# A change to a kernel

A Trainium2 kernel in Tile. Each change is traced through the code before it is run; then its result is given, and at the end why.

## The inputs

From the reference program:

~~~python
D_MODEL = 1024
BATCH = 1
SEQ = 512
DEPTH = 2
HEAD_DIM = 64
N_HEADS_FOX = 8
N_HEADS_MOBA = 8
MIX_WIDTH = (N_HEADS_FOX + N_HEADS_MOBA) * HEAD_DIM
FOX_QKV_W = 3 * N_HEADS_FOX * HEAD_DIM
MOBA_QKV_W = 3 * N_HEADS_MOBA * HEAD_DIM
EVEN_IN_W = FOX_QKV_W + N_HEADS_FOX + MOBA_QKV_W + MIX_WIDTH
Q_BLOCK = 128
MOBA_BLOCK = 256
MOBA_TOPK = 3
ROPE_THETA = 500000.0
ROT_DIM = HEAD_DIM // 4
CONV_WIDTH = 31
CONV_CH = D_MODEL
NORM_EPS = 1e-6
LN_EPS = 1e-5
kernel_name = "fox_moba_conformer_hybrid"
_drawn_inputs = setup_inputs
def setup_inputs(seed: int = 0) -> dict:
    key = jax.random.key(seed)
    ks = jax.random.split(key, 16)
    f32 = jnp.float32
    nrm = lambda k, shape, s: jax.random.normal(k, shape, f32) * s
    return {
        "x": jax.random.normal(ks[0], (BATCH, SEQ, D_MODEL), f32),
        "l0_norm": 1.0 + nrm(ks[1], (D_MODEL,), 0.02),
        "l0_w_in": nrm(ks[2], (D_MODEL, EVEN_IN_W), D_MODEL ** -0.5),
        "l0_b_f": jnp.linspace(2.0, 7.0, N_HEADS_FOX, dtype=f32) + nrm(ks[3], (N_HEADS_FOX,), 0.1),
        "l0_qn_fox": 1.0 + nrm(ks[4], (HEAD_DIM,), 0.02),
        "l0_kn_fox": 1.0 + nrm(ks[5], (HEAD_DIM,), 0.02),
        "l0_qn_moba": 1.0 + nrm(ks[6], (HEAD_DIM,), 0.02),
        "l0_kn_moba": 1.0 + nrm(ks[7], (HEAD_DIM,), 0.02),
        "l0_w_out": nrm(ks[8], (MIX_WIDTH, D_MODEL), MIX_WIDTH ** -0.5),
        "l1_norm": 1.0 + nrm(ks[9], (D_MODEL,), 0.02),
        "l1_w_in": nrm(ks[10], (D_MODEL, 3 * CONV_CH), D_MODEL ** -0.5),
        "l1_conv_w": nrm(ks[11], (CONV_WIDTH, 1, CONV_CH), CONV_WIDTH ** -0.5),
        "l1_conv_b": nrm(ks[12], (CONV_CH,), 0.02),
        "l1_ln_g": 1.0 + nrm(ks[13], (CONV_CH,), 0.02),
        "l1_ln_b": nrm(ks[14], (CONV_CH,), 0.02),
        "l1_w_out": nrm(ks[15], (CONV_CH, D_MODEL), CONV_CH ** -0.5),
    }
def setup_inputs(seed=0):
    import zlib
    import numpy as np
    out = dict(_drawn_inputs(seed))
    spreads = {}
    factors = {'l0_norm': 8.0,
     'l0_qn_fox': 8.0,
     'l0_kn_fox': 8.0,
     'l0_qn_moba': 8.0,
     'l0_kn_moba': 8.0,
     'l1_norm': 23.429,
     'l1_conv_b': 24.31,
     'l1_ln_g': 47.5,
     'l1_ln_b': 49.117}
    for name, (base, spread) in spreads.items():
        noise = np.random.default_rng([zlib.crc32(name.encode()), seed]).standard_normal(out[name].shape)
        drawn = base * np.exp(spread * noise) if base else spread * noise
        out[name] = __import__('jax').numpy.asarray(drawn.astype(out[name].dtype))
    for name, factor in factors.items():
        out[name] = (out[name] * factor).astype(out[name].dtype)
    return out
~~~

## The kernel

This version passes the check below.

~~~python
from contextlib import ExitStack
import concourse.bass as bass
import concourse.tile as tile
from concourse import mybir
from concourse._compat import with_exitstack
from concourse.masks import make_identity
F32 = mybir.dt.float32
F32R = mybir.dt.float32r
BF = mybir.dt.bfloat16
I32 = mybir.dt.int32
AF = mybir.ActivationFunctionType
ALU = mybir.AluOpType
AX = mybir.AxisListType
P = 128
S = 512
NT = S // P
D = 1024
KC = D // P
HD = 64
NH = 8
WIN0 = 4104
CONV = 31
NORM_EPS = 1e-6
LN_EPS = 1e-5
BIG = 1e30
WC = 256
WPAD = 260
POOLT = [11] * 8
DMAS = range(22, 34)
APARTS = 2
TMB = 5
NU = 3
def SPLIT_ENG(i, nc):
    if i in DMAS:
        return None
    return nc.gpsimd if (2 <= i < 16 and i % 2 == 0) or i in (17, 18, 19) else nc.vector
PB = 4
PTB = 4
STK = 1
HP = None
HP1 = None
WPARTS = 1
BK = (3, 2, 2)
PACE = (0.5, 0.7, 0.7, 0.5)
@with_exitstack
def tile_kernel(ctx: ExitStack, tc: tile.TileContext, x, l0_norm, l0_w_in, l0_b_f, l0_qn_fox,
                l0_kn_fox, l0_qn_moba, l0_kn_moba, l0_w_out, l1_norm, l1_w_in, l1_conv_w,
                l1_conv_b, l1_ln_g, l1_ln_b, l1_w_out, rope_tab, out):
    nc = tc.nc
    V, A, G, T, SY = nc.vector, nc.scalar, nc.gpsimd, nc.tensor, nc.sync
    xr = x.rearrange("b s d -> (b s) d")
    outr = out.rearrange("b s d -> (b s) d")
    consts = ctx.enter_context(tc.tile_pool(name="consts", bufs=1))
    main = ctx.enter_context(tc.tile_pool(name="main", bufs=1))
    small = ctx.enter_context(tc.tile_pool(name="small", bufs=4))
    dram = ctx.enter_context(tc.tile_pool(name="dram", bufs=1, space=bass.MemoryType.DRAM))
    ps = ctx.enter_context(tc.tile_pool(name="ps", bufs=1, space=bass.MemoryType.PSUM))
    def bank(tag, bufs):
        return ps.tile([P, 512], F32, tag=tag, name=tag, bufs=bufs)
    def mmbank():
        return bank("mm", BK[0])
    def tpbank():
        return bank("tp", BK[1])
    def sbank():
        return bank("s", BK[2])
    def bc_row(src, n, parts=P):
        return bass.AP(tensor=src.tensor, offset=src.offset, ap=[[0, parts], [1, n]])
    l1p = []
    def flat(pool, dt, tag, n, bufs, wide=WPAD):
        x = pool.tile([P, KC * wide], dt, tag=tag, name=tag, bufs=bufs)
        return x[:, :KC * n].rearrange("p (k n) -> p k n", k=KC)
    def load_w(src, row, c0, n, parts):
        st = flat(main, F32, "wst", n, 2)
        m = KC // parts
        for k in range(0, KC, m):
            ap = bass.AP(tensor=src.tensor, offset=src.offset + c0 + k * P * row,
                         ap=[[row, P], [row * P, m], [1, n]])
            SY.dma_start(st[:, k:k + m, :], ap)
        return st, n
    def split_w(w, ring, eng, parts):
        st, n = w
        if ring == "main":
            hi, lo = flat(main, F32R, "whi", n, 2), flat(main, F32R, "wlo", n, 2)
        else:
            hi, lo = (flat(l1p[0], F32R, "wx", n, 4, WC) for _ in range(2))
        m = KC // parts
        for k in range(0, KC, m):
            ks = slice(k, k + m)
            A.activation(hi[:, ks], st[:, ks], AF.Copy)
            if eng is None:
                A.activation(lo[:, ks], st[:, ks], AF.Copy, scale=-1.0)
            else:
                eng.tensor_tensor(lo[:, ks], st[:, ks], hi[:, ks].bitcast(F32), op=ALU.subtract)
        if eng is None:
            G.dma_start(lo.bitcast(F32), st, accum_op=ALU.add)
        return hi, lo
    def big(name, dt=F32):
        return main.tile([P, KC, S], dt, tag="big", name=name, bufs=3)
    attn = tc.tile_pool(name="attn", bufs=1)
    at = attn.__enter__()
    grow0 = at.tile([1, D], F32, tag="pt", name="grow0", bufs=PTB)
    SY.dma_start(grow0, bc_row(l0_norm, D, 1))
    xt = []
    for t in range(NT):
        xt.append(at.tile([P, D], F32, tag="qk", name="xt", bufs=4))
    def fetch_x(t):
        SY.dma_start(xt[t], xr[t * P:(t + 1) * P, :])
    FQ, FK, FV, MQ, MK, MV, GT = 0, 512, 1024, 1544, 2056, 2568, 3080
    wsrc = [(l0_w_in, WIN0, c, n) for c, n in (
        (MQ, WC), (MK, WC), (MV, WC), (MQ + WC, WC), (MK + WC, WC), (MV + WC, WC),
        (FV + 260, 260), (FQ, WC), (FK, WC), (FV, 260), (FQ + WC, WC), (FK + WC, WC),
        (GT, WC), (GT + WC, WC), (GT + 2 * WC, WC), (GT + 3 * WC, WC))]
    wsrc += [(l0_w_out, D, c * WC, WC) for c in range(4)]
    for c in range(4):
        wsrc += [(l1_w_in, 3 * D, c * WC, WC), (l1_w_in, 3 * D, D + c * WC, WC)]
    wsrc += [(l1_w_in, 3 * D, 2 * D + c * WC, WC) for c in range(4)]
    wsrc += [(l1_w_out, D, c * WC, WC) for c in range(4)]
    rings = ["main"] * 16 + ["main", "main", "x", "x"] * 3 + ["main", "main", "x", "x"] + ["main"] * 4
    raw, wts = {}, {}
    def fetch(i):
        if i < len(wsrc):
            raw[i] = load_w(*wsrc[i], 4 if i == 0 else 1)
    def split(i):
        if i < len(wsrc):
            wts[i] = split_w(raw.pop(i), rings[i], SPLIT_ENG(i, nc), APARTS if i in DMAS else 4 if i == 0 or 17 <= i < 24 else WPARTS)
    fetch_x(0)
    fetch(0)
    fetch_x(1)
    fetch_x(2)
    fetch_x(3)
    fetch(1)
    identf = consts.tile([P, P], F32, name="identf")
    make_identity(nc, identf)
    identb = consts.tile([P, P], BF, name="identb")
    V.tensor_copy(identb, identf)
    jp = at.tile([P, S], I32, tag="p", name="jp", bufs=PB)
    G.iota(jp, pattern=[[1, S]], base=0, channel_multiplier=-1)
    maskb = consts.tile([P, P], BF, name="maskb")
    V.tensor_scalar(maskb, jp[:, :P], 0.0, BIG, op0=ALU.is_gt, op1=ALU.mult)
    tri = consts.tile([P, S], F32, name="tri")
    V.tensor_scalar(tri, jp, 0.0, None, op0=ALU.is_ge)
    mhalf = consts.tile([P, 32], F32, name="mhalf")
    V.memset(mhalf, -0.5)
    grows = at.tile([4, 2, HD], F32, tag="sq", name="grows", bufs=2)
    for i, g in enumerate((l0_qn_fox, l0_kn_fox, l0_qn_moba, l0_kn_moba)):
        SY.dma_start(grows[i:i + 1], bass.AP(tensor=g.tensor, offset=g.offset,
                                             ap=[[0, 1], [0, 2], [1, HD]]))
    gains = consts.tile([P, 4], F32, name="gains")
    pgn = bank("o", 1)
    T.transpose(pgn[:, :4], grows.rearrange("g h d -> g (h d)"), identf[:4, :4])
    V.tensor_copy(gains, pgn[:, :4])
    rope = consts.tile([P, 2, NT, 16], F32, name="rope")
    SY.dma_start(rope, rope_tab)
    grope = consts.tile([P, 2, 16], F32, name="grope")
    for i, g in enumerate((l0_qn_moba, l0_kn_moba)):
        SY.dma_start(grope[:, i, :], bc_row(g, 16))
    bfb = consts.tile([P, NH], F32, name="bfb")
    SY.dma_start(bfb, bc_row(l0_b_f, NH))
    ropeA, ropeB = [], []
    for i in range(2):
        a = consts.tile([P, NT, 16], F32, name=f"ropeA{i}")
        G.tensor_tensor(a, rope[:, 0], grope[:, i, None, :].to_broadcast([P, NT, 16]), op=ALU.mult)
        b = consts.tile([P, NT, 16], F32, name=f"ropeB{i}")
        for h in range(2):
            o, s = slice(8 * h, 8 * h + 8), slice(8 - 8 * h, 16 - 8 * h)
            G.tensor_tensor(b[:, :, o], rope[:, 1, :, o],
                            grope[:, i, None, s].to_broadcast([P, NT, 8]), op=ALU.mult)
        ropeA.append(a)
        ropeB.append(b)
    for h in range(2):
        for i in (2, 3):
            V.memset(gains[h * HD:h * HD + 16, i:i + 1], 1.0)
    gsc = consts.tile([P, 4], F32, name="gsc")
    for i in range(4):
        V.tensor_scalar(gsc[:, i:i + 1], gains[:, i:i + 1], -0.125 if i % 2 == 0 else 1.0, None,
                        op0=ALU.mult)
    def rms_scale(xin, junk):
        ss = small.tile([P, 1], F32, tag="ss", name="ss")
        A.activation(junk, xin, AF.Square, accum_out=ss)
        return rms_rstd(ss)
    def rms_rstd(ss):
        v = small.tile([P, 1], F32, tag="vv", name="vv")
        V.tensor_scalar(v, ss, 1.0 / D, NORM_EPS, op0=ALU.mult, op1=ALU.add)
        r = small.tile([P, 1], F32, tag="rr", name="rr")
        G.tensor_tensor(r, v, mhalf[:, :1], op=ALU.pow)
        return r
    def to_channels(src, dhi, dlo, t):
        for half in range(2):
            pt = tpbank()
            for j in range(4):
                k = half * 4 + j
                T.transpose(pt[:, j * P:(j + 1) * P], src[:, k * P:(k + 1) * P], identf)
            ptv = pt.rearrange("p (k t) -> p k t", k=4)
            oh = dhi[:, half * 4:half * 4 + 4, t * P:(t + 1) * P]
            ol = dlo[:, half * 4:half * 4 + 4, t * P:(t + 1) * P]
            A.activation(oh, ptv, AF.Copy)
            V.tensor_tensor(ol, ptv, oh.bitcast(F32), op=ALU.subtract)
    ones1 = consts.tile([1, P], F32, name="ones1")
    V.memset(ones1, 1.0)
    def gain_rows(row):
        pg = [sbank(), sbank()]
        for h in range(2):
            T.matmul(pg[h], ones1, row[:, h * 512:h * 512 + 512], start=True, stop=True)
        return pg
    def scaled(dst, xin, r, pg):
        for h in range(2):
            cs = slice(h * 512, h * 512 + 512)
            V.scalar_tensor_tensor(dst[:, cs], xin[:, cs], r, pg[h], op0=ALU.mult, op1=ALU.mult)
    hhi, hlo = big("hhi", F32R), big("hlo", F32R)
    pg0 = gain_rows(grow0)
    for t in range(NT):
        hn = at.tile([P, D], F32, tag="v", name="hn", bufs=2)
        r = rms_scale(xt[t], hn)
        scaled(hn, xt[t], r, pg0)
        to_channels(hn, hhi, hlo, t)
        if t == 0:
            split(0)
    def tok_mm(po, n, ahi, alo, t, w):
        whi, wlo = w
        ts = slice(t * P, (t + 1) * P)
        for k in range(KC):
            T.matmul(po, ahi[:, k, ts], whi[:, k, :n], start=k == 0, stop=False)
            T.matmul(po, ahi[:, k, ts], wlo[:, k, :n], start=False, stop=False)
            T.matmul(po, alo[:, k, ts], whi[:, k, :n], start=False, stop=k == KC - 1)
    def ch_mm(po, ahi, alo, w, ct, c0=0, n=S):
        whi, wlo = w
        cs = slice(ct * P, (ct + 1) * P)
        for k in range(KC):
            a, b = ahi[:, k, c0:c0 + n], alo[:, k, c0:c0 + n]
            T.matmul(po, whi[:, k, cs], a, start=k == 0, stop=False)
            T.matmul(po, whi[:, k, cs], b, start=False, stop=False)
            T.matmul(po, wlo[:, k, cs], a, start=False, stop=k == KC - 1)
    qk = {}
    vt = {}
    zf = consts.tile([P, NT, NH], F32, name="zf")
    def qk_chunk(i, key, rope_i=None):
        w = wts.pop(i)
        raw_t = at.tile([P, NT, WC], F32, tag="qk", name="qk", bufs=4)
        ss = small.tile([P, NT, 4], F32, tag="ssq", name="ssq")
        for t in range(NT):
            po = mmbank()
            tok_mm(po[:, :WC], WC, hhi, hlo, t, w)
            A.activation(raw_t[:, t, :], po[:, :WC], AF.Copy)
            sq = at.tile([P, WC], F32, tag="sq", name="sq", bufs=2)
            A.activation(sq, po[:, :WC], AF.Square)
            V.reduce_sum(ss[:, t, :], sq.rearrange("p (h d) -> p h d", h=4), axis=AX.X)
            if t < NT - 1:
                yield
        v = small.tile([P, NT, 4], F32, tag="vq", name="vq")
        V.tensor_scalar(v, ss, 1.0 / HD, NORM_EPS, op0=ALU.mult, op1=ALU.add)
        r = small.tile([P, NT, 4], F32, tag="rq", name="rq")
        G.tensor_tensor(r, v, mhalf[:, :16].rearrange("p (t h) -> p t h", t=NT), op=ALU.pow)
        r4 = raw_t.rearrange("p t (h d) -> p t h d", h=4)
        V.tensor_tensor(r4, r4, r[:, :, :, None].to_broadcast([P, NT, 4, HD]), op=ALU.mult)
        if rope_i is not None:
            ta = at.tile([P, NT, 4, 16], F32, tag="ta", name="ta", bufs=1)
            tb = at.tile([P, NT, 4, 16], F32, tag="tb", name="tb", bufs=1)
            bcA = ropeA[rope_i][:, :, None, :].to_broadcast([P, NT, 4, 16])
            G.tensor_tensor(ta, r4[:, :, :, 0:16], bcA, op=ALU.mult)
            for h in range(2):
                o, s = slice(8 * h, 8 * h + 8), slice(8 - 8 * h, 16 - 8 * h)
                G.tensor_tensor(tb[:, :, :, o], r4[:, :, :, s],
                                ropeB[rope_i][:, :, None, o].to_broadcast([P, NT, 4, 8]),
                                op=ALU.mult)
            G.tensor_tensor(r4[:, :, :, 0:16], ta, tb, op=ALU.add)
        qk[key] = raw_t
        yield
    def v_chunk(i, grp, c, n):
        w = wts.pop(i)
        if grp not in vt:
            vt[grp] = at.tile([P, NT, 512], F32, tag="v", name="v", bufs=2)
        for t in range(NT):
            po = mmbank()
            tok_mm(po[:, :n], n, hhi, hlo, t, w)
            c0 = 0 if c == 0 else (260 if n == 260 else WC)
            m = min(n, 512 - c0)
            A.activation(vt[grp][:, t, c0:c0 + m], po[:, :m], AF.Copy)
            if m < n:
                V.tensor_copy(zf[:, t, :], po[:, m:n])
            if t == NT - 1 and n > m:
                forget()
            yield
    cdram = dram.tile([NH, S], F32, name="cdram")
    def forget():
        z = consts.tile([P, NT, NH], F32, name="fz")
        V.tensor_tensor(z, zf, bfb[:, None, :].to_broadcast([P, NT, NH]), op=ALU.add)
        na = consts.tile([P, NT, NH], F32, name="fna")
        V.scalar_tensor_tensor(na, z, -1.0, z, op0=ALU.mult, op1=ALU.min)
        e = consts.tile([P, NT, NH], F32, name="fe")
        A.activation(e, na, AF.Exp)
        u = consts.tile([P, NT, NH], F32, name="fu")
        V.tensor_scalar(u, e, 1.0, None, op0=ALU.add)
        ln = consts.tile([P, NT, NH], F32, name="fln")
        A.activation(ln, u, AF.Ln)
        d = consts.tile([P, NT, NH], F32, name="fd")
        V.scalar_tensor_tensor(d, u, -1.0, e, op0=ALU.add, op1=ALU.subtract)
        ru = consts.tile([P, NT, NH], F32, name="fru")
        V.reciprocal(ru, u)
        V.tensor_tensor(d, d, ru, op=ALU.mult)
        V.tensor_tensor(d, d, ln, op=ALU.subtract)
        lf = consts.tile([P, NT, NH], F32, name="lf")
        V.scalar_tensor_tensor(lf, z, 0.0, d, op0=ALU.min, op1=ALU.add)
        pc = bank("o", 1)
        for t in range(NT):
            T.matmul(pc[:NH, t * P:S], lf[:, t, :], tri[:, :S - t * P], start=t == 0,
                     stop=t == NT - 1, skip_group_check=True)
        ct = at.tile([NH, S], F32, tag="cb", name="ct", bufs=2)
        V.tensor_copy(ct, pc[:NH, :])
        SY.dma_start(cdram, ct)
    ot = big("ot")
    ev = [0]
    last_exp = [None]
    def stacks(grp, pr, gi):
        q = qk[grp, "q", pr // 2]
        k = qk[grp, "k", pr // 2]
        cs = slice((pr % 2) * P, (pr % 2) * P + P)
        out_ = {}
        pq = tpbank()
        for t in range(NT):
            T.transpose(pq[:, t * P:(t + 1) * P], q[:, t, cs], identf)
        gq = gsc[:, gi:gi + 1]
        gk = gsc[:, gi + 1:gi + 2]
        halves = (slice(0, HD), slice(HD, P))
        for h in range(2):
            n, o = halves[h], halves[1 - h]
            s = at.tile([P, S], F32R, tag=f"qs{h}", name=f"qs{h}", bufs=2)
            A.activation(s[n], pq[n], AF.Copy, scale=gq[n])
            V.scalar_tensor_tensor(s[o], pq[n], gq[n], s[n].bitcast(F32), op0=ALU.mult,
                                   op1=ALU.subtract)
            out_["q", h] = s
        pk = tpbank()
        for t in range(NT):
            T.transpose(pk[:, t * P:(t + 1) * P], k[:, t, cs], identf)
        kl = at.tile([P, S], F32R, tag="kl", name="kl", bufs=2)
        for h in range(2):
            n, o = halves[h], halves[1 - h]
            s = at.tile([P, S], F32R, tag=f"ks{h}", name=f"ks{h}", bufs=2)
            A.activation(s[n], pk[n], AF.Copy, scale=gk[n])
            A.activation(s[o], pk[n], AF.Copy, scale=gk[n])
            V.scalar_tensor_tensor(kl[n], pk[n], gk[n], s[n].bitcast(F32), op0=ALU.mult,
                                   op1=ALU.subtract)
            out_["k", h] = s
        out_["kl"] = kl
        return out_
    def tile_of(grp, t, h, st, cb, pt):
        n = slice(h * HD, (h + 1) * HD)
        ts = slice(t * P, (t + 1) * P)
        w = (t + 1) * P
        wm = max(w, 256)
        po = sbank()
        T.matmul(po[:, :wm], st["q", h][:, ts], st["k", h][:, :wm], start=True, stop=False,
                 skip_group_check=True)
        T.matmul(po[:, :wm], st["q", h][n, ts], st["kl"][n, :wm], start=False, stop=False,
                 skip_group_check=True)
        T.matmul(po[:, ts], identb, maskb, start=False, stop=True, skip_group_check=True)
        p = at.tile([P, S], F32, tag="p", name="p", bufs=PB)
        nm = small.tile([P, 1], F32, tag="nm", name="nm")
        if cb is not None:
            V.tensor_tensor_reduce(p[:, :w], po[:, :w], cb[:, :w], 1.0, 3e38, ALU.add, ALU.min, nm)
            src = p[:, :w]
        else:
            V.tensor_reduce(nm, po[:, :w], axis=AX.X, op=ALU.min)
            src = po[:, :w]
        sm = small.tile([P, 1], F32, tag="sm", name="sm")
        last_exp[0] = A.activation(p[:, :w], src, AF.Exp, bias=nm, scale=-1.0, accum_out=sm)
        r = small.tile([P, 1], F32, tag="rs", name="rs")
        V.reciprocal(r, sm)
        V.tensor_scalar(p[:, :w], p[:, :w], r, None, op0=ALU.mult)
        tp = tpbank()
        for j in range(t + 1):
            T.transpose(tp[:, j * P:(j + 1) * P], p[:, j * P:(j + 1) * P], identf)
        dst = pt[:, 0:t + 1, ts]
        srcv = tp[:, :w].rearrange("p (k q) -> p k q", q=P)
        ev[0] += 1
        if ev[0] % 2:
            A.activation(dst, srcv, AF.Copy)
        else:
            V.tensor_copy(dst, srcv)
    pairs = [("moba", 0, 2, 4), ("moba", 1, 2, 5), ("moba", 2, 2, 6), ("moba", 3, 2, 7),
             ("fox", 0, 0, 0), ("fox", 1, 0, 1), ("fox", 2, 0, 2), ("fox", 3, 0, 3)]
    sts = {}
    def attention():
        for i, (grp, pr, gi, slot) in enumerate(pairs):
            if i not in sts:
                advance(need_qk[i])
                sts[i] = stacks(grp, pr, gi)
            st = sts.pop(i)
            pts, cbs = [], []
            for h in range(2):
                pts.append(at.tile([P, NT, S], F32, tag="pt", name="pt", bufs=PTB))
                cb = None
                if grp == "fox":
                    hd = 2 * pr + h
                    cb = at.tile([P, S], F32, tag="cb", name="cb", bufs=2)
                    SY.dma_start(cb, cdram[hd:hd + 1, :].to_broadcast([P, S]))
                cbs.append(cb)
            for t in range(NT):
                for h in range(2):
                    tile_of(grp, t, h, st, cbs[h], pts[h])
                    yield
                if t == STK and i + 1 < len(pairs):
                    advance(need_qk[i + 1])
                    g2, p2, i2, _ = pairs[i + 1]
                    with tc.high_priority(HP):
                        sts[i + 1] = stacks(g2, p2, i2)
            advance(need_v[i])
            po = bank("o", 1)
            for kt in range(NT):
                for h in range(2):
                    hd = 2 * pr + h
                    T.matmul(po[h * HD:(h + 1) * HD, kt * P:],
                             vt[grp][:, kt, hd * HD:(hd + 1) * HD], pts[h][:, kt, kt * P:],
                             start=kt == 0, stop=kt == NT - 1, skip_group_check=True)
            A.activation(ot[:, slot, :], po, AF.Copy)
    graw = {}
    def gate_chunk(i, c):
        w = wts.pop(i)
        graw[c] = at.tile([P, 2, S], F32, tag="qk", name="graw", bufs=4)
        for ct in range(2):
            po = mmbank()
            ch_mm(po, hhi, hlo, w, ct)
            V.tensor_copy(graw[c][:, ct, :], po)
            yield
    def step(i, f, *a):
        fetch(i + 2)
        split(i + 1)
        f(i, *a)
    def dense():
        for i, f, a in ((0, qk_chunk, (("moba", "q", 0), 0)), (1, qk_chunk, (("moba", "k", 0), 1)),
                        (2, v_chunk, ("moba", 0, WC)),
                        (3, qk_chunk, (("moba", "q", 1), 0)), (4, qk_chunk, (("moba", "k", 1), 1)),
                        (5, v_chunk, ("moba", 1, WC)),
                        (6, v_chunk, ("fox", 1, 260)), (7, qk_chunk, (("fox", "q", 0),)),
                        (8, qk_chunk, (("fox", "k", 0),)), (9, v_chunk, ("fox", 0, 260)),
                        (10, qk_chunk, (("fox", "q", 1),)), (11, qk_chunk, (("fox", "k", 1),)),
                        (12, gate_chunk, (0,)), (13, gate_chunk, (1,)), (14, gate_chunk, (2,)),
                        (15, gate_chunk, (3,))):
            fetch(i + 2)
            split(i + 1)
            yield from f(i, *a)
    need_qk = (8, 8, 20, 20, 36, 36, 48, 48)
    need_v = (12, 12, 24, 24, 40, 40, 40, 40)
    dn, done = dense(), 0
    def advance(n):
        nonlocal done
        while done < min(n, 64):
            next(dn, None)
            done += 1
    att = attention()
    total = 0.0
    for tl in range(64):
        with tc.high_priority(HP):
            next(att)
        total = max(total, done) + PACE[tl // 16]
        advance(int(total))
    with tc.high_priority(HP):
        next(att, None)
    advance(10 ** 6)
    mhi, mlo = big("mhi", F32R), big("mlo", F32R)
    for k in range(KC):
        g = graw[k // 2][:, k % 2, :]
        with tc.issue_after(last_exp[0].ins):
            A.activation(g, g, AF.Silu)
        V.tensor_tensor(ot[:, k, :], ot[:, k, :], g, op=ALU.mult)
        A.activation(mhi[:, k, :], ot[:, k, :], AF.Copy)
        V.tensor_tensor(mlo[:, k, :], ot[:, k, :], mhi[:, k, :].bitcast(F32), op=ALU.subtract)
    attn.__exit__(None, None, None)
    l1 = ctx.enter_context(tc.tile_pool(name="l1", bufs=1))
    l1p.append(l1)
    grow1 = l1.tile([P, D], F32, name="grow1")
    SY.dma_start(grow1, bc_row(l1_norm, D))
    x1 = l1.tile([P, NT, D], F32, name="x1")
    for t in range(NT):
        SY.dma_start(x1[:, t, :], xr[t * P:(t + 1) * P, :])
    cwr = l1.tile([CONV, D], F32, tag="hn", name="cwr", bufs=1)
    SY.dma_start(cwr, l1_conv_w.rearrange("w o c -> (w o) c"))
    vrow = l1.tile([3 * KC, P], F32, name="vrow")
    for i, s in enumerate((l1_conv_b, l1_ln_g, l1_ln_b)):
        SY.dma_start(vrow[i * KC:(i + 1) * KC, :], s.rearrange("(k p) -> k p", p=P))
    cw = l1.tile([P, KC, 32], F32, name="cw")
    vecs = l1.tile([P, 3, KC], F32, name="vecs")
    pcw = sbank()
    for c in range(KC):
        T.transpose(pcw[:, c * 32:c * 32 + CONV], cwr[:, c * P:(c + 1) * P], identf[:CONV, :CONV])
    V.tensor_copy(cw[:, :, :CONV], pcw[:, :KC * 32].rearrange("p (k w) -> p k w", k=KC)[:, :, :CONV])
    pvc = sbank()
    T.transpose(pvc[:, :3 * KC], vrow, identf[:3 * KC, :3 * KC])
    V.tensor_copy(vecs.rearrange("p a b -> p (a b)"), pvc[:, :3 * KC])
    cbias, lng, lnb = vecs[:, 0, :], vecs[:, 1, :], vecs[:, 2, :]
    nhi, nlo = big("nhi", F32R), l1.tile([P, KC, S], F32R, name="nlo")
    ssp = l1.tile([P, NT, 4], F32, name="ssp")
    def out0(i, c, t):
        po = mmbank()
        tok_mm(po[:, :WC], WC, mhi, mlo, t, wts[i])
        xs = x1[:, t, c * WC:(c + 1) * WC]
        V.tensor_tensor(xs, po[:, :WC], xs, op=ALU.add)
        jk = l1.tile([P, WC], F32, tag="tm", name="jk", bufs=TMB)
        A.activation(jk, xs, AF.Square, accum_out=ssp[:, t, c:c + 1])
    def norm1(t):
        ss = small.tile([P, 1], F32, tag="ss", name="ss1")
        V.reduce_sum(ss, ssp[:, t, :], axis=AX.X)
        r = rms_rstd(ss)
        hn = l1.tile([P, D], F32, tag="hn", name="hn", bufs=1)
        V.scalar_tensor_tensor(hn, x1[:, t, :], r, grow1, op0=ALU.mult, op1=ALU.mult)
        to_channels(hn, nhi, nlo, t)
    PADL = 32
    OFF = PADL - (CONV - 1)
    ups = []
    for b in range(NU):
        u = l1.tile([P, PADL + S], F32, tag=f"u{b}", name=f"u{b}")
        V.memset(u[:, :PADL], 0.0)
        ups.append(u)
    stats = l1.tile([P, NT, KC, 6], F32, name="stats")
    def glu(ct, wv, wg, pv, pg, n0, n):
        u = ups[ct % NU]
        for c0 in range(n0, n0 + n, 256):
            ch_mm(pg[:, c0:c0 + 256], nhi, nlo, wg, ct % 2, c0, 256)
            ch_mm(pv[:, c0:c0 + 256], nhi, nlo, wv, ct % 2, c0, 256)
        sg = l1.tile([P, S], F32, tag="sg", name="sg", bufs=2)
        A.activation(sg[:, :n], pg[:, n0:n0 + n], AF.Sigmoid)
        V.tensor_tensor(u[:, PADL + n0:PADL + n0 + n], pv[:, n0:n0 + n], sg[:, :n], op=ALU.mult)
    def conv(ct, acc, pacc, n0, n):
        u = ups[ct % NU]
        nv = CONV - POOLT[ct]
        o = slice(n0, n0 + n)
        def tap(i):
            return u[:, OFF + i + n0:OFF + i + n0 + n], cw[:, ct, i:i + 1]
        v, w = tap(0)
        V.tensor_scalar(acc[:, o], v, w, cbias[:, ct:ct + 1], op0=ALU.mult, op1=ALU.add)
        v, w = tap(nv)
        A.activation(pacc[:, o], v, AF.Copy, scale=w)
        for i in range(1, nv):
            v, w = tap(i)
            V.scalar_tensor_tensor(acc[:, o], v, w, acc[:, o], op0=ALU.mult, op1=ALU.add)
        for i in range(nv + 1, CONV):
            tm = l1.tile([P, S], F32, tag="tm", name="tm", bufs=TMB)
            v, w = tap(i)
            A.activation(tm[:, :n], v, AF.Copy, scale=w)
            G.tensor_tensor(pacc[:, o], pacc[:, o], tm[:, :n], op=ALU.add)
        V.tensor_tensor(pacc[:, o], acc[:, o], pacc[:, o], op=ALU.add)
    def conv_out(ct, pacc):
        pt = tpbank()
        for t in range(NT):
            T.transpose(pt[:, t * P:(t + 1) * P], pacc[:, t * P:(t + 1) * P], identf)
        for t in range(NT):
            V.bn_stats(stats[:, t, ct, :], pt[:, t * P:(t + 1) * P])
        A.activation(ctok[:, :, ct * P:(ct + 1) * P], pt.rearrange("p (t c) -> p t c", t=NT), AF.Copy)
    def new_pacc():
        return l1.tile([P, S], F32, tag="pacc", name="pacc", bufs=2)
    nf, nsp = [18], [17]
    def ahead(n):
        while nsp[0] < n:
            split(nsp[0])
            nsp[0] += 1
            fetch(nf[0])
            nf[0] += 1
    ahead(18)
    for t in range(NT):
        out0(16, 0, t)
    ahead(20)
    for t in range(NT):
        out0(17, 1, t)
    ahead(22)
    HT = S // 2
    for t in range(NT):
        if t == 3:
            pv0, pg0 = mmbank(), mmbank()
            glu(0, wts[20], wts[21], pv0, pg0, 0, HT)
        out0(18, 2, t)
        out0(19, 3, t)
        with tc.high_priority(HP1):
            norm1(t)
    ctok = main.tile([P, NT, D], F32, tag="big", name="ctok", bufs=3)
    zs = big("zs")
    def z_chunk(i, c):
        w = wts.pop(i)
        for j in range(2):
            ct = 2 * c + j
            po = mmbank()
            ch_mm(po, nhi, nlo, w, j)
            A.activation(zs[:, ct, :], po, AF.Copy)
    ahead(24)
    accs = [sbank(), sbank()]
    paccs = [new_pacc(), new_pacc()]
    pv1, pg1 = mmbank(), bank("o", 1)
    glu(1, wts[20], wts[21], pv1, pg1, 0, HT)
    conv(0, accs[0], paccs[0], 0, HT)
    glu(0, wts[20], wts[21], pv0, pg0, HT, HT)
    conv(1, accs[1], paccs[1], 0, HT)
    glu(1, wts[20], wts[21], pv1, pg1, HT, HT)
    ahead(26)
    for ct in range(2):
        conv(ct, accs[ct], paccs[ct], HT, HT)
        conv_out(ct, paccs[ct])
    for c in range(1, 4):
        i = 20 + 2 * c
        for j in range(2):
            glu(2 * c + j, wts[i], wts[i + 1], mmbank(), mmbank(), 0, S)
        ahead(i + 6)
        for j in range(2):
            acc, pacc = sbank(), new_pacc()
            conv(2 * c + j, acc, pacc, 0, S)
            conv_out(2 * c + j, pacc)
    for c in range(4):
        z_chunk(28 + c, c)
        ahead(min(33 + c, 34))
    uhi = [l1.tile([P, KC, HT], F32R, tag="wx", name="uhi", bufs=4) for _ in range(2)]
    ulo = [l1.tile([P, KC, HT], F32R, tag="wx", name="ulo", bufs=4) for _ in range(2)]
    mv = l1.tile([P, NT, 2], F32, name="mv")
    for t in range(NT):
        V.bn_aggr(mv[:, t, :], stats[:, t, :, :])
    vv = l1.tile([P, NT], F32, name="lnv")
    V.tensor_scalar(vv, mv[:, :, 1], LN_EPS, None, op0=ALU.add)
    rs = l1.tile([P, NT], F32, name="lnr")
    G.tensor_tensor(rs, vv, mhalf[:, :NT], op=ALU.pow)
    for k in range(KC):
        A.activation(zs[:, k, :], zs[:, k, :], AF.Silu)
    for h in range(2):
        hs = slice(h * HT, h * HT + HT)
        for t in (2 * h, 2 * h + 1):
            V.tensor_scalar(ctok[:, t, :], ctok[:, t, :], mv[:, t, 0:1], rs[:, t:t + 1],
                            op0=ALU.subtract, op1=ALU.mult)
        for k in range(KC):
            pt = tpbank()
            for t in range(2):
                T.transpose(pt[:, t * P:(t + 1) * P], ctok[:, 2 * h + t, k * P:(k + 1) * P], identf)
            c = l1.tile([P, HT], F32, tag="c", name="c", bufs=3)
            A.activation(c, pt[:, :HT], AF.Silu, bias=lnb[:, k:k + 1], scale=lng[:, k:k + 1])
            V.tensor_tensor(c, c, zs[:, k, hs], op=ALU.mult)
            A.activation(uhi[h][:, k, :], c, AF.Copy)
            V.tensor_tensor(ulo[h][:, k, :], c, uhi[h][:, k, :].bitcast(F32), op=ALU.subtract)
    def out1_chunk(i, c):
        w = wts.pop(i)
        for t in range(NT):
            po = mmbank()
            tok_mm(po[:, :WC], WC, uhi[t // 2], ulo[t // 2], t % 2, w)
            xs = x1[:, t, c * WC:(c + 1) * WC]
            V.tensor_tensor(xs, po[:, :WC], xs, op=ALU.add)
            SY.dma_start(outr[t * P:(t + 1) * P, c * WC:(c + 1) * WC], xs)
    for c in range(4):
        out1_chunk(32 + c, c)
        ahead(min(36, 35 + c))
_INS = ["x", "l0_norm", "l0_w_in", "l0_b_f", "l0_qn_fox", "l0_kn_fox", "l0_qn_moba", "l0_kn_moba",
        "l0_w_out", "l1_norm", "l1_w_in", "l1_conv_w", "l1_conv_b", "l1_ln_g", "l1_ln_b", "l1_w_out"]
def _rope_table():
    import numpy as np
    inv = (500000.0 ** (-np.arange(8) / 8.0)).astype(np.float32)
    ang = (np.arange(S, dtype=np.float32)[:, None] * inv[None, :]).astype(np.float64)
    c, s = np.cos(ang), np.sin(ang)
    tab = np.stack([np.concatenate([c, c], 1), np.concatenate([-s, s], 1)])
    tab = tab.reshape(2, NT, P, 16).transpose(2, 0, 1, 3)
    return np.ascontiguousarray(tab.astype(np.float32))
def kernel(**inputs):
    import numpy as _np
    import concourse.bacc as _bacc
    import concourse.tile as _tile
    from concourse import mybir as _mybir
    from concourse.bass_utils import run_bass_kernel_spmd as _run
    nc = _bacc.Bacc("TRN2", target_bir_lowering=False, num_devices=1)
    arrays, args = {}, []
    host = {n: _np.ascontiguousarray(inputs[n]) for n in _INS}
    host["rope_tab"] = _rope_table()
    for name, a in host.items():
        arrays[f"in_{name}_dram"] = a
        args.append(nc.dram_tensor(f"in_{name}_dram", a.shape, _mybir.dt.from_np(a.dtype),
                                   kind="ExternalInput").ap())
    args.append(nc.dram_tensor("out_0_dram", (1, S, D), _mybir.dt.float32, kind="ExternalOutput").ap())
    with _tile.TileContext(nc, schedule_with_timeline_sim=True) as tc:
        tile_kernel(tc, *args)
    r = _run(nc, [arrays], core_ids=[0])
    return r.results[0]["out_0_dram"]
~~~

## The check

Each version is built for the chip and then run in the instruction-level simulator with its race detector on. The run must end, and the outputs must be finite and agree with the reference within bounds. A version can fail by a data race, a semaphore race, a deadlock, NaN or inf, wrong values, a read of memory that it has not written, or a refusal by the build. The simulator fills memory that was never written with NaN and refuses most reads of bytes that still belong to an earlier tile. Tile gives a tile its slot at its first write; tiles of one tag take their slots in the order in which the code first writes them, while other ready work may be reordered; a deadlock over slots is found when the kernel is built. The race detector takes semaphore waits and drains, with what follows from them, as order. Queue order serves between TensorE's matmuls and transposes, except in the row-tile case below; on another engine it does not order a compute instruction's write after an earlier compute instruction's read, whatever the distance. It also counts as data races, when nothing orders them, two engines on one PSUM bank and 32-partition quadrant, reads included; two matmuls from different row tiles of one tiling mode into one bank and quadrant; and two Pool instructions in which different Q7 cores both read or both write the same 16 partitions, the cores being counted from each operand's start partition. A wait on an engine's compute instruction covers its earlier compute instructions. Most reads of SBUF or PSUM bytes last written under another tensor's name are refused, padding included.

## Change 1, to the kernel above

~~~diff
--- before.py
+++ after.py
@@ -33,14 +33,19 @@
 def SPLIT_ENG(i, nc):
     if i in DMAS:
         return None
-    return nc.gpsimd if (2 <= i < 16 and i % 2 == 0) or i in (17, 18, 19) else nc.vector
+    return nc.gpsimd if (i < 16 and i % 2 == 0) or i in (17, 18, 19) else nc.vector
+def XLO(t, nc):
+    return nc.vector
 PB = 4
 PTB = 4
 STK = 1
+KORD = (4, 5, 6, 7, 0, 1, 2, 3)
+SPR = 1
+WARM = 7
+WARM2 = 2
 HP = None
 HP1 = None
-WPARTS = 1
-BK = (3, 2, 2)
+WPARTS = 4
 PACE = (0.5, 0.7, 0.7, 0.5)
 @with_exitstack
 def tile_kernel(ctx: ExitStack, tc: tile.TileContext, x, l0_norm, l0_w_in, l0_b_f, l0_qn_fox,
@@ -57,15 +62,17 @@
     ps = ctx.enter_context(tc.tile_pool(name="ps", bufs=1, space=bass.MemoryType.PSUM))
     def bank(tag, bufs):
         return ps.tile([P, 512], F32, tag=tag, name=tag, bufs=bufs)
+    l1p = []
+    turn = [0]
     def mmbank():
-        return bank("mm", BK[0])
+        turn[0] += len(l1p)
+        return bank("mm", 2) if turn[0] % 3 < 2 else bank("st", 1)
     def tpbank():
-        return bank("tp", BK[1])
+        return bank("tp", 2)
     def sbank():
-        return bank("s", BK[2])
+        return bank("s", 2)
     def bc_row(src, n, parts=P):
         return bass.AP(tensor=src.tensor, offset=src.offset, ap=[[0, parts], [1, n]])
-    l1p = []
     def flat(pool, dt, tag, n, bufs, wide=WPAD):
         x = pool.tile([P, KC * wide], dt, tag=tag, name=tag, bufs=bufs)
         return x[:, :KC * n].rearrange("p (k n) -> p k n", k=KC)
@@ -98,13 +105,15 @@
         return main.tile([P, KC, S], dt, tag="big", name=name, bufs=3)
     attn = tc.tile_pool(name="attn", bufs=1)
     at = attn.__enter__()
-    grow0 = at.tile([1, D], F32, tag="pt", name="grow0", bufs=PTB)
-    SY.dma_start(grow0, bc_row(l0_norm, D, 1))
+    grow0 = at.tile([KC, P], F32, tag="cb", name="grow0", bufs=2)
+    SY.dma_start(grow0, l0_norm.rearrange("(k p) -> k p", p=P))
     xt = []
     for t in range(NT):
         xt.append(at.tile([P, D], F32, tag="qk", name="xt", bufs=4))
-    def fetch_x(t):
-        SY.dma_start(xt[t], xr[t * P:(t + 1) * P, :])
+    def fetch_x(t, parts):
+        m = D // parts
+        for c in range(0, D, m):
+            SY.dma_start(xt[t][:, c:c + m], xr[t * P:(t + 1) * P, c:c + m])
     FQ, FK, FV, MQ, MK, MV, GT = 0, 512, 1024, 1544, 2056, 2568, 3080
     wsrc = [(l0_w_in, WIN0, c, n) for c, n in (
         (MQ, WC), (MK, WC), (MV, WC), (MQ + WC, WC), (MK + WC, WC), (MV + WC, WC),
@@ -123,24 +132,24 @@
     def split(i):
         if i < len(wsrc):
             wts[i] = split_w(raw.pop(i), rings[i], SPLIT_ENG(i, nc), APARTS if i in DMAS else 4 if i == 0 or 17 <= i < 24 else WPARTS)
-    fetch_x(0)
+    fetch_x(0, 2)
     fetch(0)
-    fetch_x(1)
-    fetch_x(2)
-    fetch_x(3)
+    for t in range(1, NT):
+        fetch_x(t, 1)
     fetch(1)
     identf = consts.tile([P, P], F32, name="identf")
     make_identity(nc, identf)
     identb = consts.tile([P, P], BF, name="identb")
     V.tensor_copy(identb, identf)
-    jp = at.tile([P, S], I32, tag="p", name="jp", bufs=PB)
-    G.iota(jp, pattern=[[1, S]], base=0, channel_multiplier=-1)
+    def distance(n):
+        jp = at.tile([P, S], I32, tag="p", name="jp", bufs=PB)
+        G.iota(jp[:, :n], pattern=[[1, n]], base=0, channel_multiplier=-1)
+        return jp[:, :n]
     maskb = consts.tile([P, P], BF, name="maskb")
-    V.tensor_scalar(maskb, jp[:, :P], 0.0, BIG, op0=ALU.is_gt, op1=ALU.mult)
-    tri = consts.tile([P, S], F32, name="tri")
-    V.tensor_scalar(tri, jp, 0.0, None, op0=ALU.is_ge)
+    V.tensor_scalar(maskb, distance(P), 0.0, BIG, op0=ALU.is_gt, op1=ALU.mult)
     mhalf = consts.tile([P, 32], F32, name="mhalf")
     V.memset(mhalf, -0.5)
+    A.activation(small.tile([P, 1], F32, tag="vv", name="first"), mhalf[:, :1], AF.Square)
     grows = at.tile([4, 2, HD], F32, tag="sq", name="grows", bufs=2)
     for i, g in enumerate((l0_qn_fox, l0_kn_fox, l0_qn_moba, l0_kn_moba)):
         SY.dma_start(grows[i:i + 1], bass.AP(tensor=g.tensor, offset=g.offset,
@@ -174,10 +183,6 @@
     for i in range(4):
         V.tensor_scalar(gsc[:, i:i + 1], gains[:, i:i + 1], -0.125 if i % 2 == 0 else 1.0, None,
                         op0=ALU.mult)
-    def rms_scale(xin, junk):
-        ss = small.tile([P, 1], F32, tag="ss", name="ss")
-        A.activation(junk, xin, AF.Square, accum_out=ss)
-        return rms_rstd(ss)
     def rms_rstd(ss):
         v = small.tile([P, 1], F32, tag="vv", name="vv")
         V.tensor_scalar(v, ss, 1.0 / D, NORM_EPS, op0=ALU.mult, op1=ALU.add)
@@ -195,33 +200,58 @@
             ol = dlo[:, half * 4:half * 4 + 4, t * P:(t + 1) * P]
             A.activation(oh, ptv, AF.Copy)
             V.tensor_tensor(ol, ptv, oh.bitcast(F32), op=ALU.subtract)
-    ones1 = consts.tile([1, P], F32, name="ones1")
-    V.memset(ones1, 1.0)
-    def gain_rows(row):
-        pg = [sbank(), sbank()]
+    idle = at.tile([P, 512], BF, tag="p", name="idle", bufs=PB)
+    V.memset(idle, 0.0)
+    pw = mmbank()
+    for _ in range(WARM):
+        T.matmul(pw, idle[:, :P], idle, start=True, stop=True)
+    hhi, hlo = big("hhi", F32R), big("hlo", F32R)
+    gcol = consts.tile([P, KC], F32, name="gcol")
+    pg = sbank()
+    T.transpose(pg[:, :KC], grow0, identf[:KC, :KC])
+    V.tensor_copy(gcol, pg[:, :KC])
+    rinv = consts.tile([P, NT], F32, name="rinv")
+    ssx = consts.tile([P, NT], F32, name="ssx")
+    rdram = dram.tile([NT, P], F32, name="rdram")
+    rbc = at.tile([P, S], F32, name="rbc")
+    for t in range(NT):
+        hn = at.tile([P, KC, P], F32, tag="v", name="hn", bufs=2)
         for h in range(2):
-            T.matmul(pg[h], ones1, row[:, h * 512:h * 512 + 512], start=True, stop=True)
-        return pg
-    def scaled(dst, xin, r, pg):
-        for h in range(2):
-            cs = slice(h * 512, h * 512 + 512)
-            V.scalar_tensor_tensor(dst[:, cs], xin[:, cs], r, pg[h], op0=ALU.mult, op1=ALU.mult)
-    hhi, hlo = big("hhi", F32R), big("hlo", F32R)
-    pg0 = gain_rows(grow0)
-    for t in range(NT):
-        hn = at.tile([P, D], F32, tag="v", name="hn", bufs=2)
-        r = rms_scale(xt[t], hn)
-        scaled(hn, xt[t], r, pg0)
-        to_channels(hn, hhi, hlo, t)
+            pt = tpbank()
+            for j in range(4):
+                k = h * 4 + j
+                T.transpose(pt[:, j * P:(j + 1) * P], xt[t][:, k * P:(k + 1) * P], identf)
+            ks, ts = slice(h * 4, h * 4 + 4), slice(t * P, (t + 1) * P)
+            if t == 0:
+                for _ in range(WARM2):
+                    T.matmul(pw, idle[:, :P], idle, start=True, stop=True)
+            V.tensor_tensor(hn[:, ks], pt.rearrange("p (k t) -> p k t", k=4),
+                            gcol[:, ks, None].to_broadcast([P, 4, P]), op=ALU.mult)
+            A.activation(hhi[:, ks, ts], hn[:, ks], AF.Copy)
+            XLO(t, nc).tensor_tensor(hlo[:, ks, ts], hn[:, ks], hhi[:, ks, ts].bitcast(F32),
+                                     op=ALU.subtract)
         if t == 0:
             split(0)
-    def tok_mm(po, n, ahi, alo, t, w):
+        junk = at.tile([P, D], F32, tag="pt", name="junk", bufs=PTB)
+        A.activation(junk, xt[t], AF.Square, accum_out=ssx[:, t:t + 1])
+        v = small.tile([P, 1], F32, tag="vv", name="vv")
+        V.tensor_scalar(v, ssx[:, t:t + 1], 1.0 / D, NORM_EPS, op0=ALU.mult, op1=ALU.add)
+        G.tensor_tensor(rinv[:, t:t + 1], v, mhalf[:, :1], op=ALU.pow)
+    def spread_rinv():
+        pr = tpbank()
+        T.transpose(pr[:NT, :P], rinv, identf)
+        rt = at.tile([NT, P], F32, name="rt")
+        V.tensor_scalar(rt, pr[:NT, :P], 0.5, None, op0=ALU.mult)
+        SY.dma_start(rdram, rt)
+        SY.dma_start(rbc, rdram.rearrange("(o t) p -> o (t p)", o=1).to_broadcast([P, S]))
+    def tok_mm(po, n, ahi, alo, t, w, late=False, order=range(KC)):
         whi, wlo = w
         ts = slice(t * P, (t + 1) * P)
-        for k in range(KC):
-            T.matmul(po, ahi[:, k, ts], whi[:, k, :n], start=k == 0, stop=False)
-            T.matmul(po, ahi[:, k, ts], wlo[:, k, :n], start=False, stop=False)
-            T.matmul(po, alo[:, k, ts], whi[:, k, :n], start=False, stop=k == KC - 1)
+        prods = [(a, b, k) for k in order for a, b in ((ahi, whi), (ahi, wlo), (alo, whi))]
+        if late:
+            prods = [(a, b, k) for a, b in ((ahi, whi), (alo, whi), (ahi, wlo)) for k in range(KC)]
+        for i, (a, b, k) in enumerate(prods):
+            T.matmul(po, a[:, k, ts], b[:, k, :n], start=i == 0, stop=i == len(prods) - 1)
     def ch_mm(po, ahi, alo, w, ct, c0=0, n=S):
         whi, wlo = w
         cs = slice(ct * P, (ct + 1) * P)
@@ -239,10 +269,10 @@
         ss = small.tile([P, NT, 4], F32, tag="ssq", name="ssq")
         for t in range(NT):
             po = mmbank()
-            tok_mm(po[:, :WC], WC, hhi, hlo, t, w)
-            A.activation(raw_t[:, t, :], po[:, :WC], AF.Copy)
+            tok_mm(po[:, :WC], WC, hhi, hlo, t, w, i == 0)
+            A.activation(raw_t[:, t, :], po[:, :WC], AF.Copy, scale=rinv[:, t:t + 1])
             sq = at.tile([P, WC], F32, tag="sq", name="sq", bufs=2)
-            A.activation(sq, po[:, :WC], AF.Square)
+            A.activation(sq, po[:, :WC], AF.Square, scale=rinv[:, t:t + 1])
             V.reduce_sum(ss[:, t, :], sq.rearrange("p (h d) -> p h d", h=4), axis=AX.X)
             if t < NT - 1:
                 yield
@@ -274,9 +304,9 @@
             tok_mm(po[:, :n], n, hhi, hlo, t, w)
             c0 = 0 if c == 0 else (260 if n == 260 else WC)
             m = min(n, 512 - c0)
-            A.activation(vt[grp][:, t, c0:c0 + m], po[:, :m], AF.Copy)
+            A.activation(vt[grp][:, t, c0:c0 + m], po[:, :m], AF.Copy, scale=rinv[:, t:t + 1])
             if m < n:
-                V.tensor_copy(zf[:, t, :], po[:, m:n])
+                V.tensor_scalar(zf[:, t, :], po[:, m:n], rinv[:, t:t + 1], None, op0=ALU.mult)
             if t == NT - 1 and n > m:
                 forget()
             yield
@@ -300,6 +330,8 @@
         V.tensor_tensor(d, d, ln, op=ALU.subtract)
         lf = consts.tile([P, NT, NH], F32, name="lf")
         V.scalar_tensor_tensor(lf, z, 0.0, d, op0=ALU.min, op1=ALU.add)
+        tri = at.tile([P, S], F32, tag="p", name="tri", bufs=PB)
+        V.tensor_scalar(tri, distance(S), 0.0, None, op0=ALU.is_ge)
         pc = bank("o", 1)
         for t in range(NT):
             T.matmul(pc[:NH, t * P:S], lf[:, t, :], tri[:, :S - t * P], start=t == 0,
@@ -315,7 +347,7 @@
         k = qk[grp, "k", pr // 2]
         cs = slice((pr % 2) * P, (pr % 2) * P + P)
         out_ = {}
-        pq = tpbank()
+        pq = bank("st", 1)
         for t in range(NT):
             T.transpose(pq[:, t * P:(t + 1) * P], q[:, t, cs], identf)
         gq = gsc[:, gi:gi + 1]
@@ -328,7 +360,7 @@
             V.scalar_tensor_tensor(s[o], pq[n], gq[n], s[n].bitcast(F32), op0=ALU.mult,
                                    op1=ALU.subtract)
             out_["q", h] = s
-        pk = tpbank()
+        pk = bank("st", 1)
         for t in range(NT):
             T.transpose(pk[:, t * P:(t + 1) * P], k[:, t, cs], identf)
         kl = at.tile([P, S], F32R, tag="kl", name="kl", bufs=2)
@@ -419,12 +451,12 @@
         for ct in range(2):
             po = mmbank()
             ch_mm(po, hhi, hlo, w, ct)
-            V.tensor_copy(graw[c][:, ct, :], po)
+            g = graw[c][:, ct, :]
+            V.tensor_tensor(g, po, rbc, op=ALU.mult)
+            e = at.tile([P, S], F32, tag="e", name="e", bufs=1)
+            last_exp[0] = A.activation(e, g, AF.Tanh)
+            V.scalar_tensor_tensor(g, e, 1.0, g, op0=ALU.add, op1=ALU.mult)
             yield
-    def step(i, f, *a):
-        fetch(i + 2)
-        split(i + 1)
-        f(i, *a)
     def dense():
         for i, f, a in ((0, qk_chunk, (("moba", "q", 0), 0)), (1, qk_chunk, (("moba", "k", 0), 1)),
                         (2, v_chunk, ("moba", 0, WC)),
@@ -437,6 +469,8 @@
                         (15, gate_chunk, (3,))):
             fetch(i + 2)
             split(i + 1)
+            if i == SPR:
+                spread_rinv()
             yield from f(i, *a)
     need_qk = (8, 8, 20, 20, 36, 36, 48, 48)
     need_v = (12, 12, 24, 24, 40, 40, 40, 40)
@@ -457,11 +491,8 @@
         next(att, None)
     advance(10 ** 6)
     mhi, mlo = big("mhi", F32R), big("mlo", F32R)
-    for k in range(KC):
-        g = graw[k // 2][:, k % 2, :]
-        with tc.issue_after(last_exp[0].ins):
-            A.activation(g, g, AF.Silu)
-        V.tensor_tensor(ot[:, k, :], ot[:, k, :], g, op=ALU.mult)
+    for k in KORD:
+        V.tensor_tensor(ot[:, k, :], ot[:, k, :], graw[k // 2][:, k % 2, :], op=ALU.mult)
         A.activation(mhi[:, k, :], ot[:, k, :], AF.Copy)
         V.tensor_tensor(mlo[:, k, :], ot[:, k, :], mhi[:, k, :].bitcast(F32), op=ALU.subtract)
     attn.__exit__(None, None, None)
@@ -491,7 +522,7 @@
     ssp = l1.tile([P, NT, 4], F32, name="ssp")
     def out0(i, c, t):
         po = mmbank()
-        tok_mm(po[:, :WC], WC, mhi, mlo, t, wts[i])
+        tok_mm(po[:, :WC], WC, mhi, mlo, t, wts[i], order=KORD)
         xs = x1[:, t, c * WC:(c + 1) * WC]
         V.tensor_tensor(xs, po[:, :WC], xs, op=ALU.add)
         jk = l1.tile([P, WC], F32, tag="tm", name="jk", bufs=TMB)
~~~

### Trace

1. Hunks in the diff's order.
 - `SPLIT_ENG` gives split 0 to Pool; `XLO`, `KORD`, `SPR`, `WARM` and `WARM2` are new; `WPARTS` becomes 4.
 - PSUM tags: `mm` goes from 3 to 2 bufs and a new tag `st` has 1. `mmbank` chooses between them by `turn`.
 - `grow0` becomes [8,128] in tag `cb`; `fetch_x` takes parts.
 - `jp`/`tri` go through `distance(n)`, with `tri` in tag `p`.
 - A dummy Square reads `mhalf`.
 - Layer 0 norm: transpose raw x, multiply by `gcol`, split into `hhi`/`hlo`; `rinv` is applied after the matmuls. `idle`, `pw`, `ssx`, `rdram`, `rbc` and `rt` are new.
 - `tok_mm` gains `late` and `order`.
 - `qk_chunk`, `v_chunk` and the `zf` copy scale by `rinv`.
 - `stacks` uses `bank("st", 1)`.
 - `gate_chunk` computes the gate through Tanh, with new tile `e`.
 - `spread_rinv` is called at i == 1; the final Silu loop goes; `out0` uses `order=KORD`.

2. PSUM space. Tags: `mm` 2, `st` 1, `tp` 2, `s` 2, `o` 1, which makes 8 banks of one 2 KiB bank each. The Trainium skill's PSUM page gives 8 banks per partition, so they fit exactly.

3. SBUF space during attention, bytes per partition.
 - main: six `wst`/`whi`/`wlo` slots of 8·260·4 = 8320 make 49920; three `big` of 16384 make 49152; sum 99072.
 - consts after the change: identf 512, identb 256, maskb 256, mhalf 128, gains 32, rope 512, grope 128, bfb 32, ropeA/B 1024, gsc 32, gcol/rinv/ssx 96, zf 128, eight forget tiles 1024; sum 4160.
 - attn: pt 32768, qk 16384, p 8192, sq 2048, v 16384, ta/tb 2048, cb 4096, qs 8192, ks 8192, kl 4096, sum 102400; new rbc 2048, e 2048, rt 512, giving 107008.
 - small: nine tags of 4, padded to 32 or 64 bytes, 1536.
 - Total 211776, against about 208 KiB from the SBUF page. It fits with about 1 KiB left.

4. Is the new norm sound in value? `hn` holds x·gain with channels on partitions; `gcol[:, k]` is the gain of channel k·128+p, from the transpose of `grow0` [8,128] by `identf[:KC,:KC]`. `rinv[:, t]` is one value per token, and q, k and v outputs have tokens on partitions, so a [P,1] scale fits. The gate has channels on partitions, so it needs a row: `rbc` holds 0.5·rinv for each token. With g = 0.5y, `(tanh(g)+1)*g` = y·sigmoid(y), which is silu(y). `mhi` and `ot` are unaffected in value by `KORD`; only the order of their writes and the summation order change. Values agree.

5. Who writes before reads? `split(0)` follows t = 0. `rinv` is fully written for t = 0..3 before `spread_rinv` reads it. `rbc` is read from step i = 12 on, after the DRAM round trip of `rdram`, which Tile orders. The `idle` memset precedes `pw` matmuls. Operands: `V.tensor_tensor` has one PSUM input and one SBUF input; Pool reads only `raw`/`hi` and `v`/`mhalf` in SBUF. Nothing reads stale bytes here.

6. Does `st` in `stacks` lock up? `pq` is read by the two `qs` blocks before `pk` is first written, and nothing that frees `pq` needs `pk`. One slot serves in turn.

7. Now `mmbank`: `turn[0] += len(l1p)`; `return bank("mm", 2) if turn[0] % 3 < 2 else bank("st", 1)`. During attention `l1p` is empty, `turn` stays 0 and every call is `mm`. After `l1p.append(l1)` each call adds 1.
 - `out0(16, 0, t)`: turns 1..4 → mm, st, mm, mm.
 - `out0(17, 1, t)`: turns 5..8 → st, mm, mm, st.
 - t = 0: turns 9, 10 → mm, mm. t = 1: 11, 12 → st, mm. t = 2: 13, 14 → mm, st.
 - t = 3: `pv0, pg0 = mmbank(), mmbank()` takes turns 15 and 16; 15 % 3 = 0 and 16 % 3 = 1, so both are `mm`.
 - `out0(18, 2, 3)`: turn 17, 17 % 3 = 2 → st.
 - `out0(19, 3, 3)`: turn 18, 18 % 3 = 0 → mm.
 No other code calls `mmbank` between.

8. Can turn 18 get its slot? `glu(0, ..., pv0, pg0, 0, HT)` first writes `pg0` and `pv0`, ahead of it in code order, so these own the two `mm` slots. A slot frees only after all accessors of its tile. The last accessors of both are in `glu(0, wts[20], wts[21], pv0, pg0, HT, HT)`: matmuls into columns 256..511, then the Sigmoid and multiply reading them. So the `po` of `out0(19, 3, 3)` waits for that second half.

9. What does the second half need? `ch_mm(..., c0=256, 256)` reads `nhi[:, k, 256:512]`, tokens of t = 2 and t = 3. Those of t = 3 come from `norm1(3)`, which reduces `ssp[:, 3, :]` and reads `x1[:, 3, :]`. Column c = 3 of both is written only by `out0(19, 3, 3)`: the add of `po` into `xs` and the Square with `accum_out=ssp[:, t, c:c + 1]`. So the chain is po(turn 18) → pv0/pg0 release → second half → `norm1(3)` → po(turn 18).

10. Could reordering break the cycle? First writes within one tag follow code order, so turn 18 cannot be written before `pg0` and `pv0`. Letting the first half of glu 0 wait instead is thereby excluded. Neither tile has an early release, since one tile object spans both halves. In the old code `BK[0]` was 3, and the third slot served both `out0` calls at t = 3; now the third bank is `st`, which only turn 17 receives. The cycle stands on every schedule.

11. Remaining places: `pv1` at turn 19 is `mm` too and would wait on `pv0`, but glu 0's second half does not need `pv1`, so that alone is no cycle. Later pairs release as soon as their glu ends.

12. Weighing: steps 2 to 6 found no earlier refusal or wrong value. The slot cycle of steps 8 to 10 is certain and would be found while the kernel is built, so the forecast is a deadlock over the `mm` slots at `out0(19, 3, 3)`.

Verdict before the run: it deadlocks (chance of passing: 4 in 100).

### Result

The version deadlocked.

~~~text
DeadlockException: Deadlock detected!
Tile mm_4194 (needed by I-4195, InstMatmult from kernel.py::254) is waiting for a slot of tag 'mm' (without tag= or offset=, a tile's tag is its name) of pool 'ps' (bufs=2); all of that tag's slots are held by mm_4113, mm_4114.
Tile wx_4255 (needed by I-4257, InstActivation from kernel.py::96) is waiting for a slot of tag 'wx' (without tag= or offset=, a tile's tag is its name) of pool 'l1' (bufs=4); all of that tag's slots are held by wx_3731, wx_3732, wx_4246, wx_4247.
Tile wst_4534 (needed by I-4535, InstDMACopy from kernel.py::85) is waiting for a slot of tag 'wst' (without tag= or offset=, a tile's tag is its name) of pool 'main' (bufs=2); all of that tag's slots are held by wst_4253, wst_4262.
Tile whi_4527 (needed by I-4529, InstActivation from kernel.py::96) is waiting for a slot of tag 'whi' (without tag= or offset=, a tile's tag is its name) of pool 'main' (bufs=2); all of that tag's slots are held by whi_3855, whi_3867.
Tile wlo_4528 (needed by I-4530, InstActivation from kernel.py::98) is waiting for a slot of tag 'wlo' (without tag= or offset=, a tile's tag is its name) of pool 'main' (bufs=2); all of that tag's slots are held by wlo_3856, wlo_3868.
If the tiles on a line above must be live at the same time, raise bufs= for their tag or give some of them another tag.
  line 699, in kernel: with _tile.TileContext(nc, schedule_with_timeline_sim=True) as tc:
~~~

## Trying a fix

Steps 8 to 10 found this: mm_4113 and mm_4114 are pv0 and pg0, mm_4194 is turn 18. The wx, wst, whi and wlo lines wait behind it. One mm slot must stay free, so pg0 takes st; pv1 takes mm explicitly, since its turn would now pick st.

~~~diff
--- before.py
+++ after.py
@@ -596,5 +596,5 @@
     for t in range(NT):
         if t == 3:
-            pv0, pg0 = mmbank(), mmbank()
+            pv0, pg0 = bank("mm", 2), bank("st", 1)
             glu(0, wts[20], wts[21], pv0, pg0, 0, HT)
         out0(18, 2, t)
@@ -614,5 +614,5 @@
     accs = [sbank(), sbank()]
     paccs = [new_pacc(), new_pacc()]
-    pv1, pg1 = mmbank(), bank("o", 1)
+    pv1, pg1 = bank("mm", 2), bank("o", 1)
     glu(1, wts[20], wts[21], pv1, pg1, 0, HT)
     conv(0, accs[0], paccs[0], 0, HT)
~~~

At t = 3 the two out0 calls now take turns 15 and 16, both mm, and share the slot beside pv0; pv1 follows there. Later glu pairs start at turn 17 and never need st twice, so each pair gets its banks. PSUM stays at 8 banks and SBUF is unchanged. The remaining risk is a race or wrong value in the new norm or gate that the deadlock hid. Chance of passing: 88 in 100.

The patched version passed the check.

The run confirms that the slot cycle is gone and that no second fault lay behind it; the version was not run on a chip. The patch cures the fault and adds no order beyond bank reuse: `pv0`, `pg0` and `pv1` leave the count in `turn`. "One mm slot must stay free" is too strong: `pv0` and `pg0` in `mm` with both `out0` calls on `st` would also break this cycle. The `pv1` line was not tested alone.

## Why change 1 failed

A slot is held until its tile's last access, and tiles of one tag are first written in the order in which the code writes them. The check states the order, and the message names the holders. In the kernel that passed, `BK[0]` = 3 gave `mmbank` one tag with a third slot, free for both `out0` calls at t = 3 whatever the count of earlier calls.

On a chip. The build stops while the instructions are being ordered, so no program exists and nothing reaches a chip.

The trace in hindsight. Steps 7 to 9 decided it; the turns recount as written, and the message confirms two holders and a waiting `tok_mm` tile.

Step 5 is false in "Pool reads only `raw`/`hi` and `v`/`mhalf` in SBUF": Pool also reads `rope`, `grope`, `r4`, `ropeA`, `ropeB`, `ta`, `tb` and, in `conv`, `pacc` and `tm`, all in SBUF. Its "`V.tensor_tensor` has one PSUM input and one SBUF input" is true of the multiplies that read `pt` and `po`, but not of every such call: the subtract into `hlo` reads `hn` and `hhi`, both in SBUF. No call has two PSUM inputs, so nothing follows from it.

Step 9 is false as worded in "Column c = 3 of both is written only by `out0(19, 3, 3)`": that column of `x1` is also loaded from `xr` before and added to in `out1_chunk` after. The sum that `norm1(3)` needs still comes only from that call, so the chain holds.

Step 10 is false as worded in "`st`, which only turn 17 receives": turns 2, 5, 8, 11 and 14 get it too; only among turns 15 to 18 is it turn 17 alone.

The space total of 211776 bytes recounts. The patched version's pass bears out the conclusions of steps 2 to 6: the banks and SBUF fit, and the values of the new norm and gate agree within the bounds. The case of step 11, `pv1` waiting on `pv0` in one tag, was not run: in the patched version a second `mm` slot is there for it.

To carry over. When a tag loses a slot, or tiles are dealt out over tags by a running counter, number the calls through the region where two tiles stay live across later work, and check that no tile which that later work needs falls on a tag whose slots are all held by tiles that cannot be released before that work is done.
